# A change to a kernel

A Trainium2 kernel in raw Bass. Each change is traced through the code before it is run; then its result is given, and at the end why.

## The inputs

From the reference program:

~~~python
D_MODEL = 1024
BATCH = 1
SEQ = 1024
DEPTH = 1
CHUNK = 64
POOL_WIDTH = D_MODEL // 2
POOL_WINDOWS = (2, 4, 8, 16)
N_POOL_GROUPS = len(POOL_WINDOWS)
POOL_GROUP = POOL_WIDTH // N_POOL_GROUPS
SB_WIDTH = D_MODEL - POOL_WIDTH
SB_HEAD_DIM = 64
SB_HEADS = SB_WIDTH // SB_HEAD_DIM
Q_BLOCK = 128
D_FF = 4 * D_MODEL
PLE_DIM = 256
IN_WIDTH = POOL_WIDTH + 3 * SB_WIDTH
EPS = 1e-6
MLA_HEADS = 8
MLA_Q_RANK = 384
MLA_KV_RANK = 256
MLA_NOPE = 64
MLA_ROPE = 32
MLA_V = 64
MLA_SCALE = 1.0 / math.sqrt(MLA_NOPE + MLA_ROPE)
ROPE_THETA = 10000.0
FOX_HEADS = 8
FOX_DIM = 64
FOX_SCALE = 1.0 / math.sqrt(FOX_DIM)
D_FF_2 = 2816
CONV_WIDTH = 3
BLOCK_Q = 128
N_ADA = 6
IN_SPLITS = (
    MLA_Q_RANK,
    MLA_KV_RANK,
    MLA_ROPE,
    FOX_HEADS * FOX_DIM,
    FOX_HEADS * FOX_DIM,
    FOX_HEADS * FOX_DIM,
    FOX_HEADS,
    D_MODEL,
    D_MODEL,
)
D_IN = sum(IN_SPLITS)
IN_OFFSETS = tuple(int(v) for v in np.cumsum(IN_SPLITS)[:-1])
_drawn_inputs = setup_inputs
def setup_inputs(seed=0):
    out = dict(first_inputs(seed))
    for name, value in second_inputs(seed + 1).items():
        if name != "x":
            out[name + "_2"] = value
    return out
def setup_inputs(seed=0):
    import zlib
    import numpy as np
    out = dict(_drawn_inputs(seed))
    spreads = {}
    factors = {'g_ple': 3.617,
     'b_ada_2': 8.0,
     'norm_mix_g_2': 8.0,
     'q_norm_g_2': 8.0,
     'w_uq_2': 6.013,
     'kv_norm_g_2': 8.0,
     'b_forget_2': 2.967,
     'norm_ffn_g_2': 3.495,
     'conv_b_2': 23.165}
    for name, (base, spread) in spreads.items():
        noise = np.random.default_rng([zlib.crc32(name.encode()), seed]).standard_normal(out[name].shape)
        drawn = base * np.exp(spread * noise) if base else spread * noise
        out[name] = __import__('jax').numpy.asarray(drawn.astype(out[name].dtype))
    for name, factor in factors.items():
        out[name] = (out[name] * factor).astype(out[name].dtype)
    return out
~~~

## The kernel

This version passes the check below. Parts that the changes do not touch are left out, as marked.

~~~python
from contextlib import ExitStack, contextmanager
import concourse.bass as bass
from concourse import mybir
F32 = mybir.dt.float32
F32R = mybir.dt.float32r
I32 = mybir.dt.int32
ALU = mybir.AluOpType
ACT = mybir.ActivationFunctionType
AX = mybir.AxisListType.X
P = 128
S = 1024
D = 1024
KD = D // P
HALF = 512
# ... lines 15 to 18 left out
HD = 64
# ... lines 20 to 24 left out
W_AT, W_TOTAL = {}, 0
# ... lines 26 to 30 left out
    at = 0
# ... lines 32 to 40 left out
STICK = [(p, c, j) for p in range(4) for c in range(4) for j in range(2 * c + 1, -1, -1)]
STICK_Q = 256
EXP_LN_TABLES = 6
class Flag:
    def __init__(self, sem, base=0):
        self.sem = sem
        self.base = base
    def at(self, n):
        return self.sem, self.base + n
# ... lines 50 to 62 left out
def _program(nc, ctx, wall, wada, x_t, p_t, c_row, cols1, cols2, b_ada, pos, consts, out):
# ... lines 64 to 66 left out
    KB = 1024
    W0 = 16512
    MAIN = W0 + 24 * KB
    TEMP = MAIN + 160 * KB
    SMALL = TEMP + 20 * KB
    def slots(name, first, n, dt=F32, shape=None):
        return nc.alloc_sbuf_tensor_at(name, shape or [P, n, S], dt, offset=MAIN + first * 4 * KB)
    def temp(name, first, n=1, dt=F32, shape=None):
        return nc.alloc_sbuf_tensor_at(name, shape or [P, n, S], dt, offset=TEMP + first * 4 * KB)
# ... lines 76 to 83 left out
    ident = small("ident", P, F32R)
    neg_ones = small("neg_ones", P, F32R)
    neg_tri = small("neg_tri", P, F32R)
    mask = small("mask", P, F32R)
# ... lines 88 to 96 left out
    ps = ctx.enter_context(nc.psum_tensor("ps", [P, 8, HALF], F32))
    def pair(n):
        return ps[:, 2 * n:2 * n + 2, :].rearrange("p b n -> p (b n)")
    def sem(name):
        return ctx.enter_context(nc.semaphore(name))
    w_landed = [sem("w_landed_0"), sem("w_landed_1")]
    w_split = sem("w_split")
    w_used = sem("w_used")
    flags, counted = [], []
    counts = (10, 18)
    def F(name):
        flags.append(Flag(sem(name), START))
        return flags[-1]
# ... lines 110 to 113 left out
    tile_lo = F("tile_lo")
    square_ready = F("square_ready")
    square_added = F("square_added")
    stat_full = F("stat_full")
    mean_ready = F("mean_ready")
    rstd_ready = F("rstd_ready")
    loaded = F("loaded")
    stored = F("stored")
    dve_step = F("dve_step")
    act_step = F("act_step")
    residual_ready = F("residual_ready")
    evac = F("evac")
    z_full, l_done, sp_done, sph_done, spl_done = (F(n) for n in ("z_full", "l_done", "sp_done", "sph_done", "spl_done"))
    sum_done, suml_done, sumh_done = F("sum_done"), F("suml_done"), F("sumh_done")
    c_full, a_done, ah_done, al_done, pv_done = F("c_full"), F("a_done"), F("ah_done"), F("al_done"), F("pv_done")
    o_free, q_split, v_split = F("o_free"), F("q_split"), F("v_split")
    score_full, max_done, exp_done, p_ready = F("score_full"), F("max_done"), F("exp_done"), F("p_ready")
    pos_ready, rope_stored = F("pos_ready"), F("rope_stored")
    acc_zero, emb_ready = F("acc_zero"), F("emb_ready")
    top_done, inverse_done = F("top_done"), F("inverse_done")
    k_in_ready, k_hi, q_hi, v_hi = F("k_in_ready"), F("k_hi"), F("q_hi"), F("v_hi")
    k_split, forget_q = F("k_split"), F("forget_q")
    turn_full, forget_rows = F("turn_full"), [F("forget_rows_0"), F("forget_rows_1")]
    gate_stored = [F("gate_stored_0"), F("gate_stored_1")]
    gates_in = [F("gates_in_0"), F("gates_in_1")]
    ada_landed = [sem("ada_landed_0"), sem("ada_landed_1")]
    x_landed = [sem(f"x_landed_{k}") for k in range(8)]
    cols_landed = sem("cols_landed")
# ... lines 142 to 147 stand in the diff
        load = mybir.InstLoadActFuncSet(name=nc.get_next_instruction_name(), act_func_set_id=EXP_LN_TABLES)
        nc.scalar.add_instruction(load)
    def load_weights(sp, g0, n):
        first, last = g0 + 3, min(g0 + n + 3, W_TOTAL)
        def load(b, slot):
            sp.wait_ge(w_split, 2 * (b - 1))
            sp.dma_start(w_raw[:, slot, :], at_row(wall, b)).then_inc(w_landed[slot], 16)
        pairs = (last - first) // 2
        if pairs > 1:
            with sp.Fori(0, pairs) as i:
                for u in range(2):
                    load(i * 2 + (first + u), (first + u) % 2)
            first += 2 * pairs
        for b in range(first, last):
            load(b, b % 2)
    def split_weights(pool, g0, n):
        first, last = g0 + 1, min(g0 + n + 1, W_TOTAL)
        def split(b, slot, landed):
            pool.wait_ge(w_landed[slot], landed)
            pool.wait_ge(w_used, b + 1)
            nc.gpsimd.tensor_tensor(w_hi[:, slot, :], w_raw[:, slot, :], one.to_broadcast([P, S]),
# ... lines 169 to 172 left out
        pairs = (last - first) // 2
# ... lines 174 to 193 left out
    def use_block(pe, b, slot, nk, per_block, x_hi, x_lo, k0, job, bank_job, ring):
        pe.wait_ge(w_split, b * 2 + 2)
        for m in range(per_block):
            pe.wait_ge(*pair_free.at(job + (m - ring + 1)))
            last = product(pe, slot, m * nk, nk, x_hi, x_lo, k0, 2 * ((bank_job + m) % ring))
            last.then_inc(tile_full.sem if m < per_block - 1 else w_used, 1)
    def first_two(pe, g0, nk, x_hi, x_lo, job, x_flag, x_from=0):
# ... lines 201 to 203 left out
        for k in range(nk):
            pe.wait_ge(*x_flag.at(x_from + k + 1))
            for u in range(2):
# ... lines 207 to 211 left out
                if k == nk - 1:
                    last.then_inc(w_used, 1)
# ... lines 214 to 225 left out
    def wait_tile(eng, b, per_block, m, tiles_before):
        if m == per_block - 1:
            eng.wait_ge(w_used, b + 3)
# ... lines 229 to 248 left out
    def act_squares(act, src, k0, n, added0=0, ready0=0):
# ... lines 250 to 287 left out
    def dve_apply(dve, src, k0, n, gain, lo_out, hi_out, o0, shift=None, done=0):
        def lo(k):
# ... lines 290 to 294 left out
            else:
                nc.vector.scalar_tensor_tensor(
                    out=lo_out[:, o0 + k, :], in0=tmp[:, k % 2, :], scalar=shift(k),
                    in1=hi_out[:, o0 + k, :].bitcast(F32), op0=ALU.add, op1=ALU.subtract
                ).then_inc(tile_lo.sem, 1)
        for k in range(n):
            if k >= 2:
                dve.wait_ge(*tile_lo.at(done + k - 1))
            nc.vector.scalar_tensor_tensor(out=tmp[:, k % 2, :], in0=src[:, k0 + k, :], scalar=gain(k),
                                           in1=rstd[:, 0, :], op0=ALU.mult, op1=ALU.mult
                                           ).then_inc(tile_tmp.sem, 1)
            if k:
                lo(k - 1)
        lo(n - 1)
    def act_apply(act, n, hi_out, o0, shift=None, done=0):
        for k in range(n):
            act.wait_ge(*tile_tmp.at(done + k + 1))
            nc.scalar.activation(hi_out[:, o0 + k, :], tmp[:, k % 2, :], ACT.Identity,
                                 bias=0.0 if shift is None else shift(k)).then_inc(tile_hi.sem, 1)
    res = slots("residual", 16, 8)
# ... lines 315 to 318 left out
    v_tok1 = temp("v_tokens_1", 0, 4, F32, [P, 8, HALF])
    C1, C2 = (lambda name, k: cols[:, COLS1[name] + k:COLS1[name] + k + 1]), \
             (lambda name, k: cols[:, COLS2[name] + k:COLS2[name] + k + 1])
    cst = slots("constants_in", 24, 1, F32, [P, 6, P])
    rstd_col = small("rstd_columns", 8)
# ... lines 324 to 329 stand in the diff
    win = temp("window_sums", 0, 2)
    dif = temp("pool_difference", 3, 2)
    with nc.Block() as block:
        @block.sync
        def _(sp):
            sp.sem_inc(w_used, 2)
            for f in flags:
                sp.sem_inc(f.sem, START)
    G = W_AT["qkvu"]
# ... lines 339 to 344 stand in the diff
                src = wall[TILE_OF[b], :, :]
            elif b == 12:
                src = wall[W_AT["pool"], :, :]
            elif b < 17:
                src = wall[V1:V1 + 4, :, (b - 13) * 256:(b - 12) * 256].rearrange("m p c -> p m c")
                dst = dst.rearrange("p (m c) -> p m c", m=4)
            else:
                src = wall[b, :, :]
            sp.dma_start(dst, src).then_inc(w_landed[b % 2], 16)
        @block.sync
        def _(sp):
            sp.dma_start(cols[:, 0:N_COLS1], cols1).then_inc(cols_landed, 16)
            load_front(sp, 0)
            for k in range(2):
                sp.dma_start(res[:, k, :], x_t[:, k, :]).then_inc(x_landed[k], 16)
            load_front(sp, 1)
            for k in range(2, 8):
                sp.dma_start(res[:, k, :], x_t[:, k, :]).then_inc(x_landed[k], 16)
            sp.dma_start(cst[:, :, :], consts[:, 0:6 * P].rearrange("p (a b) -> p a b", b=P)
                         ).then_inc(loaded.sem, 16)
            sp.dma_start(inv_count[:, :], consts[:, 6 * P:6 * P + 16]).then_inc(loaded.sem, 16)
            sp.dma_start(ada_bias[:, :], b_ada).then_inc(loaded.sem, 16)
# ... lines 367 to 373 stand in the diff
                pool.wait_ge(w_landed[b % 2], 16 * (b // 2 + 1))
                pool.wait_ge(w_used, b + 1)
                nc.gpsimd.tensor_scalar(w_hi[:, b % 2, :], w_raw[:, b % 2, :], 1.0, 1.0, ALU.mult, ALU.mult
                                        ).then_inc(w_split, 1)
                pool.wait_ge(w_split, b * 2 + 1)
                nc.gpsimd.tensor_tensor(w_lo[:, b % 2, :], w_raw[:, b % 2, :],
                                        w_hi[:, b % 2, :].bitcast(F32), ALU.subtract).then_inc(w_split, 1)
        @block.scalar
        def _(act):
            load_exp_ln()
            act.wait_ge(cols_landed, 16)
            for k in range(8):
                act.wait_ge(x_landed[k], 16)
                nc.scalar.activation(x_hi[:, k, :], res[:, k, :], ACT.Identity, scale=C1("g_mix_pre", k)
# ... lines 388 to 390 left out
                nc.scalar.activation(sq[:, k % 2, :], res[:, k, :], ACT.Square).then_inc(square_ready.sem, 1)
# ... lines 392 to 394 left out
            nc.scalar.activation(rstd[:, 0, :], ln_ms[:, 0, :], ACT.Exp, scale=-0.5).then_inc(rstd_ready.sem, 1)
# ... lines 396 to 398 left out
            nc.scalar.activation(rstd_col[:, :], rstd_col[:, :], ACT.Exp, scale=-0.5).then_inc(rstd_ready.sem, 1)
            for b in range(4, 12):
                hi, s = (q1_hi, HD ** -0.5) if b < 8 else (k1_hi, 1.0)
                act.wait_ge(*pair_free.at(b + 1))
                nc.scalar.activation(hi[:, b % 4, :], raw1[:, TILE_OF[b], :], ACT.Identity, scale=s
                                     ).then_inc(qk_hi_done.sem, 1)
                if b < 8:
                    g = b - 4
                    act.wait_ge(*tile_tmp.at(g + 1))
                    nc.scalar.activation(d_hi[:, g, :], dif[:, g % 2, :], ACT.Identity).then_inc(tile_hi.sem, 1)
            for g in range(4):
                if g < 3:
                    act.wait_ge(*tile_full.at(g + 1))
                else:
                    act.wait_ge(w_used, 12 + 3)
                nc.scalar.activation(y_pool[:, g, :], pair((g + 2) % 4), ACT.Identity, scale=C1("pool_scale", g)
                                     ).then_inc(y_pool_done.sem, 1)
            act.wait_ge(*rstd_ready.at(4))
            for t in range(8):
                if t < 7:
                    act.wait_ge(*v_full.at(t + 1))
                else:
                    act.wait_ge(w_used, 16 + 3)
# ... lines 422 to 424 left out
        def _(pe):
# ... lines 426 to 436 left out
            for g in range(4):
# ... lines 438 to 448 left out
                last.then_inc(w_used if g == 3 else tile_full.sem, 1)
            for i in range(4):
                slot = (13 + i) % 2
                pe.wait_ge(w_split, (13 + i) * 2 + 2)
                for t in range(8):
                    if i == 0 and t % 2 == 0:
                        pe.wait_ge(*y_pool_done.at(t // 2 + 1))
# ... lines 456 to 463 left out
                    if t == 7:
                        last.then_inc(w_used, 1)
# ... lines 466 to 468 left out
        def _(dve):
# ... lines 470 to 482 left out
            dve.wait_ge(*loaded.at(48))
# ... lines 484 to 492 left out
            def pool_group(g):
                nonlocal n
                u = raw1[:, U1 + g, :]
                src = u
                dve.wait_ge(*pair_free.at(g + 1))
                for e in range(g + 1):
                    dst = win[:, e % 2, :]
                    w = 1 << e
                    nc.vector.tensor_copy(dst[:, 0:w], src[:, 0:w]).then_inc(dve_step.sem, 1)
# ... lines 502 to 505 left out
                    src = dst
# ... lines 507 to 513 left out
                nc.vector.tensor_tensor(dif[:, g % 2, 0:w], src[:, 0:w], u[:, 0:w], ALU.subtract
# ... lines 515 to 517 left out
                nc.vector.scalar_tensor_tensor(out=dif[:, g % 2, w:S], in0=src[:, w:S], scalar=1.0 / w,
# ... lines 519 to 523 left out
            def low(b):
                hi, lo, s = (q1_hi, q1_lo, HD ** -0.5) if b < 8 else (k1_hi, k1_lo, 1.0)
                dve.wait_ge(*qk_hi_done.at(b - 3))
                nc.vector.scalar_tensor_tensor(out=lo[:, b % 4, :], in0=raw1[:, TILE_OF[b], :], scalar=s,
                                               in1=hi[:, b % 4, :].bitcast(F32), op0=ALU.mult,
                                               op1=ALU.subtract).then_inc(qk_lo_done.sem, 1)
            for b in range(12):
                wait_tile(dve, b, 1, 0, 0)
                nc.vector.tensor_tensor(raw1[:, TILE_OF[b], :], pair(b % 2), rstd[:, 0, :], ALU.mult
                                        ).then_inc(pair_free.sem, 1)
                if b > 4:
                    low(b - 1)
# ... lines 536 to 545 stand in the diff
        act.wait_ge(*o_free.at(n))
        nc.scalar.activation(o_low[:, 0:HALF], ps[HD:P, 6 + c, :], ACT.Copy).then_inc(evac.sem, 1)
    def o_add(dve, n, h, c, o_out, tile):
        dve.wait_ge(*evac.at(n + 1))
        dst = (o_out[h * HD:(h + 1) * HD, bass.ds(tile, 1), c * HALF:(c + 1) * HALF]
# ... lines 551 to 567 stand in the diff
        return STICK[k][2] == 0
    def on_diagonal(k):
        return STICK[k][2] == 2 * STICK[k][1]
    def columns(k):
        return slice(P if first_of_chunk(k) else 0, STICK_Q)
    def chunk_no(k):
        return 4 * STICK[k][0] + STICK[k][1]
    def sums_to(k):
        return sum(not last_of_chunk(n) for n in range(k + 1))
# ... lines 577 to 588 stand in the diff
                act.wait_ge(*z_full.at(k + 1))
                act.wait_ge(*sp_done.at(k - 3))
                nc.scalar.activation(at(e_buf, k), z_bank(k)[:, :, columns(k)], ACT.Exp).then_inc(e_done.sem, 1)
            def log(k):
                act.wait_ge(*e_done.at(k + 1))
                nc.scalar.activation(at(e_buf, k), at(e_buf, k), ACT.Ln, bias=1.0).then_inc(l_done.sem, 1)
# ... lines 595 to 628 stand in the diff
                dve.wait_ge(*l_done.at(k + 1))
                nc.vector.scalar_tensor_tensor(out=at(sp_buf, k), in0=at(e_buf, k), scalar=SOFTPLUS_TOP,
                                               in1=z_bank(k)[:, :, columns(k)], op0=ALU.min, op1=ALU.max
                                               ).then_inc(sp_done.sem, 1)
            def high(k):
                dve.wait_ge(*sp_done.at(k + 1))
                if k >= 4:
                    if last_of_chunk(k - 4):
                        dve.wait_ge(*c_full.at(k - 3))
                    else:
                        dve.wait_ge(*t_done.at(sums_to(k - 4)))
                nc.vector.tensor_copy(at(sph, k), at(sp_buf, k)).then_inc(sph_done.sem, 1)
            def low(k):
                dve.wait_ge(*sph_done.at(k + 1))
                nc.vector.tensor_tensor(at(spl, k), at(sp_buf, k), at(sph, k).bitcast(F32), ALU.subtract
                                        ).then_inc(spl_done.sem, 1)
# ... lines 645 to 695 stand in the diff
                    return
                pe.wait_ge(*t_copied.at(sums_to(k - 1)))
                for n, t in enumerate((sph, spl)):
                    last = nc.tensor.matmul(t_bank()[:, :, columns(k)], neg_ones[:, :], at(t, k),
                                            start=n == 0 and first_of_chunk(k), stop=True, skip_group_check=True)
                last.then_inc(t_done.sem, 1)
            def values(k):
# ... lines 703 to 727 stand in the diff
    G = W_AT["out1"]
    def mix_squares(act, g0, n, sq0):
        for k in range(n):
            wait_tile(act, g0 + k, 1, 0, 0)
            act.wait_ge(*square_added.at(sq0 + k - 1))
            nc.scalar.activation(sq[:, k % 2, :], pair(k % 2), ACT.Square).then_inc(square_ready.sem, 1)
    def mix_evac(dve, n, dst, sq0, added0):
        for k in range(n):
            dve.wait_ge(*square_ready.at(sq0 + k + 1))
            if k:
                dve.wait_ge(*square_added.at(added0 + k))
                nc.vector.tensor_tensor(msq[:, 0, :], msq[:, 0, :], sq[:, k % 2, :], ALU.add
                                        ).then_inc(square_added.sem, 1)
            else:
                nc.vector.tensor_copy(msq[:, 0, :], sq[:, 0, :]).then_inc(square_added.sem, 1)
            nc.vector.tensor_copy(dst[:, k, :], pair(k % 2)).then_inc(pair_free.sem, 1)
# ... lines 744 to 752 stand in the diff
        def _(pool):
            split_weights(pool, G, 8)
        @block.scalar
        def _(act):
            def square(k):
                if k >= 2:
                    act.wait_ge(*stat_full.at(k - 1))
                nc.scalar.activation(sq[:, k % 2, :], o1[:, k, :], ACT.Square).then_inc(square_ready.sem, 1)
            def pool_hi(g):
                nc.scalar.activation(y_hi[:, g, :], y_pool[:, g, :], ACT.Identity).then_inc(tile_hi.sem, 1)
# ... lines 763 to 768 left out
            for k in range(4):
# ... lines 770 to 772 left out
                nc.scalar.activation(hms[:, k % 2, :], hms[:, k % 2, :], ACT.Exp, scale=-0.5
# ... lines 774 to 777 left out
                nc.scalar.activation(y_hi[:, 4 + k, :], o1[:, k, :], ACT.Identity).then_inc(tile_hi.sem, 1)
# ... lines 779 to 781 left out
        def _(pe):
            for k in range(4):
                pe.wait_ge(*square_ready.at(k + 1))
                if k >= 2:
                    pe.wait_ge(*mean_ready.at(k - 1))
                for c in range(2):
                    last = nc.tensor.matmul(ps[:, 4 + 2 * (k % 2) + c, :], head_ones[:, :],
                                            sq[:, k % 2, c * HALF:(c + 1) * HALF], start=True, stop=True)
                last.then_inc(stat_full.sem, 1)
            dense(pe, G, 8, 8, 1, y_hi, y_lo, x_flag=tile_lo)
# ... lines 792 to 827 left out
    G = W_AT["mlp1"]
# ... lines 829 to 841 left out
    with nc.Block() as block:
        @block.sync
        def _(sp):
            sp.wait_ge(*rstd_ready.at(4))
            sp.wait_ge(*tile_tmp.at(8))
            sp.dma_start(c_act[:, 0, :], c_row).then_inc(loaded.sem, 16)
# ... lines 848 to 853 left out
            first = G + 3
# ... lines 855 to 871 left out
        def _(pool):
            split_weights(pool, G, 64)
        @block.scalar
        def _(act):
# ... lines 876 to 892 left out
            act.wait_ge(*loaded.at(16))
# ... lines 894 to 925 left out
        def _(dve):
# ... lines 927 to 945 left out
            def add_down(b, full, at):
                for u in range(2):
                    for m in range(4):
                        wait_tile(dve, b + u, 4, m, full + 3 * u)
                        nc.vector.tensor_tensor(acc[:, 4 * u + m, :], acc[:, 4 * u + m, :], pair((m + at) % 4),
                                                ALU.add).then_inc(pair_free.sem, 1)
# ... lines 952 to 971 left out
            nc.vector.tensor_tensor(ada[:, :], ada[:, :], ada_bias[:, :], ALU.add).then_inc(ada_read.sem, 1)
# ... lines 973 to 984 left out
    with nc.Block() as block:
        @block.sync
        def _(sp):
            sp.dma_start(p_raw[:, :, :], p_t).then_inc(loaded.sem, 16)
            load_weights(sp, GP, 10)
        @block.gpsimd
        def _(pool):
            split_weights(pool, GP, 10)
        @block.scalar
        def _(act):
            act_squares(act, acc, 0, 8)
            act.wait_ge(*loaded.at(16))
            for k in range(2):
                nc.scalar.activation(p_hi[:, k, :], p_raw[:, k, :], ACT.Identity).then_inc(tile_hi.sem, 1)
            act_rstd(act, 1)
            for k in range(8):
                act.wait_ge(*residual_ready.at(k + 1))
                nc.scalar.activation(x_hi[:, k, :], res[:, k, :], ACT.Identity).then_inc(tile_hi.sem, 1)
# ... lines 1003 to 1019 left out
        def _(pe):
            pe_sum_squares(pe, 8)
            pe.wait_ge(*tile_lo.at(2))
            for u in range(2):
                use_block(pe, GP + u, (GP + u) % 2, 2, 4, p_hi, p_lo, 0, 4 * u, 0, 2)
            first_two(pe, GG, 8, x_hi, x_lo, 8, tile_lo, 2)
            pe_stat(pe, 15)
            dense(pe, GG + 2, 6, 8, 1, x_hi, x_lo, job0=10)
        @block.vector
        def _(dve):
# ... lines 1030 to 1035 left out
            def add_square(k, src, flag, done, added):
# ... lines 1037 to 1041 left out
                else:
                    nc.vector.tensor_copy(msq[:, 0, :], src[:, 0, :]).then_inc(square_added.sem, 1)
# ... lines 1044 to 1092 left out
    G = W_AT["in2"]
# ... lines 1094 to 1100 left out
    with nc.Block() as block:
        @block.sync
        def _(sp):
            sp.dma_start(cols[:, 0:N_COLS2], cols2).then_inc(loaded.sem, 16)
            sp.dma_start(residual_dram, res[:, :, :]).then_inc(stored.sem, 16)
            load_weights(sp, G, 34)
        @block.gpsimd
        def _(pool):
            split_weights(pool, G, 34)
# ... lines 1110 to 1134 left out
        def _(pe):
            pe_stat(pe, 0)
            dense(pe, G, 34, 8, 1, x_hi, x_lo, x_flag=tile_lo)
        @block.vector
        def _(dve):
            dve.wait_ge(*loaded.at(16))
# ... lines 1141 to 1200 left out
        return sum(1 for m, _ in GROUPS if m < n)
# ... lines 1202 to 1206 left out
        last = [m for m in range(-STEPS, n) if prob_slot(m % STEPS) == prob_slot(n % STEPS)][-1]
# ... lines 1208 to 1214 left out
    def softmax_attention(block, scale, prob, vs, act_split, dve_split, pe_ready, operands, o_out, o_tile):
# ... lines 1216 to 1242 left out
        def _(act):
# ... lines 1244 to 1250 left out
            def hi(p, n):
# ... lines 1252 to 1258 left out
            def output(p, n):
                for k in due(n, 1):
                    act.wait_ge(*pv_done.at(p * 4 + (k + 1)))
                    o_copy(act, p * 4 + k, k % 2)
# ... lines 1263 to 1268 left out
        def _(pe):
            def scores(p, n):
# ... lines 1271 to 1275 left out
                for c in range((w + HALF - 1) // HALF):
                    ks = slice(c * HALF, min(w, (c + 1) * HALF))
                    dst = ps[:, 2 * (n % 2) + c, 0:ks.stop - ks.start]
# ... lines 1279 to 1295 left out
            def values(p, n):
                for k in due(n, 0):
                    h, c = k // 2, k % 2
                    hi, lo = (pt_hi, pt_lo) if c else (pt0_hi, pt0_lo)
# ... lines 1300 to 1302 left out
                    pe.wait_ge(*o_free.at(p * 4 + (k - 1)))
# ... lines 1304 to 1312 left out
        def _(dve):
# ... lines 1314 to 1326 left out
            def lo(p, n):
                hi, low = turned_out(n)
                for q, (m, g) in enumerate(GROUPS):
                    if m == n:
                        a, b = 4 * g, min(4 * g + 4, block_of(n) + 1)
                        dve.wait_ge(*tile_hi.at(p * NG + (q + 1)))
                        cs = slice((block_of(n) % 4) * P, (block_of(n) % 4 + 1) * P)
# ... lines 1334 to 1336 left out
            def output(p, n):
                for k in due(n, 1):
                    o_add(dve, p * 4 + k, k // 2, k % 2, o_out, o_tile(p))
# ... lines 1340 to 1360 left out
    with nc.Block() as block:
        @block.sync
        def _(sp):
            sp.dma_start(mask_in[:, :], consts[:, 5 * P:6 * P]).then_inc(loaded.sem, 16)
        @block.scalar
        def _(act):
            load_exp_ln()
            act.wait_ge(*dve_step.at(2))
            nc.scalar.activation(f_l[fr, 0, :], f_x[fr, 0, :], ACT.Abs).then_inc(act_step.sem, 1)
            act.wait_ge(*act_step.at(1))
            nc.scalar.activation(f_l[fr, 0, :], f_l[fr, 0, :], ACT.Exp, scale=-1.0).then_inc(act_step.sem, 1)
            act.wait_ge(*act_step.at(2))
            nc.scalar.activation(f_l[fr, 0, :], f_l[fr, 0, :], ACT.Ln, bias=1.0).then_inc(act_step.sem, 1)
        @block.tensor
        def _(pe):
            for m in range(4):
                if m >= 2:
                    pe.wait_ge(*evac.at(m - 1))
                for b in range(8):
                    last = nc.tensor.transpose(ps[:, 2 * (m % 2) + b // 4, (b % 4) * P:(b % 4 + 1) * P],
                                               raw2[:, FV + m, b * P:(b + 1) * P], ident_f)
                last.then_inc(turn_full.sem, 1)
        @block.vector
        def _(dve):
# ... lines 1385 to 1396 left out
            dve.wait_ge(*loaded.at(16))
# ... lines 1398 to 1421 left out
    with nc.Block() as block:
        @block.sync
        def _(sp):
            for p in range(4):
                for h in range(2):
                    row = p * 2 + (HD + h)
                    for dst, flag, heads, rows in ((k_rest[h], forget_rows[h], 2, ((0, 2), (1, 3))),
                                                   (q_rest, forget_q, 1, ((2, 0), (3, 1)))):
                        if 2 * p + h >= heads:
                            sp.wait_ge(*score_full.at(p * STEPS + 8 * (h - heads + 1)))
                        for at, src in rows:
                            sp.dma_start(dst[HD + at:HD + at + 1, :].bitcast(F32),
                                         f_rows[row:row + 1, src, :].bitcast(F32)).then_inc(flag.sem, 16)
        def act_split(act, p, n):
# ... lines 1436 to 1444 left out
            if q is not None:
# ... lines 1446 to 1448 left out
                for dst in (q_both[h * HD:(h + 1) * HD, :], q_rest[0:HD, :]):
                    nc.scalar.activation(dst, at_tile(raw2[h * HD:(h + 1) * HD, :, :], m + FQ), ACT.Copy,
                                         scale=HD ** -0.5).then_inc(q_hi.sem, 1)
            if n == 0:
                act.wait_ge(*pv_done.at(p * 4))
                nc.scalar.activation(vs2[:, :, :, 0:HD], v_pair(v_tok2, p), ACT.Copy).then_inc(v_hi.sem, 1)
# ... lines 1455 to 1499 left out
    with nc.Block() as block:
        @block.sync
        def _(sp):
            sp.dma_start(rope[:, :, :], rope_dram).then_inc(loaded.sem, 16)
            load_weights(sp, GQ, 6)
        @block.gpsimd
        def _(pool):
            split_weights(pool, GQ, 6)
        @block.scalar
        def _(act):
            act_squares(act, raw2, CQ, 3)
            act_rstd(act, 1)
            act_apply(act, 3, cx_hi, 0)
            act.wait_ge(*tile_lo.at(3))
            for k in range(2):
                nc.scalar.activation(sq[:, k, :], raw2[:, CKV + k, :], ACT.Square).then_inc(square_ready.sem, 1)
            act_rstd(act, 2)
            act_apply(act, 2, cx_hi, 3, done=3)
            for h in range(8):
                wait_tile(act, GQ + h // 2, 2, h % 2, h // 2)
                nc.scalar.activation(qm[0:HD, h, :], pair(h % 2)[0:HD, :], ACT.Copy).then_inc(act_step.sem, 1)
        @block.tensor
        def _(pe):
            pe_stat(pe, 3)
            pe_stat(pe, 5)
            dense(pe, GQ, 4, 3, 2, cx_hi, cx_lo, x_flag=tile_lo)
            pe.wait_ge(*tile_lo.at(5))
            for u in range(2):
                use_block(pe, GK + u, (GK + u) % 2, 2, 4, cx_hi, cx_lo, 3, 8 + 4 * u, 0, 2)
            for m in range(4):
                pe.wait_ge(*pair_free.at(16 + m - 1))
                for b in range(8):
                    last = nc.tensor.transpose(ps[:, 2 * (m % 2) + b // 4, (b % 4) * P:(b % 4 + 1) * P],
                                               vt[:, m, b * P:(b + 1) * P], ident_f)
                last.then_inc(turn_full.sem, 1)
        @block.vector
        def _(dve):
# ... lines 1537 to 1545 left out
            dve.wait_ge(*loaded.at(16))
# ... lines 1547 to 1583 left out
        def _(act):
            act.wait_ge(*dve_step.at(3))
            for h in range(2):
                nc.scalar.activation(m_kh[h][HD:HD + ROPE, 0, :], r_k[HD:HD + ROPE, 0, :], ACT.Identity
                                     ).then_inc(act_step.sem, 1)
        @block.vector
        def _(dve):
            rows = slice(HD, HD + ROPE)
            nc.vector.tensor_tensor(r_k[rows, 0, :], raw2[0:ROPE, KRF, :], rope_cos[0:ROPE, 0, :], ALU.mult
                                    ).then_inc(dve_step.sem, 1)
            nc.vector.tensor_tensor(k_in[rows, 0, :], raw2[ROPE:2 * ROPE, KRF, :], rope_sin[ROPE:2 * ROPE, 0, :],
                                    ALU.mult).then_inc(dve_step.sem, 1)
            dve.wait_ge(*dve_step.at(2))
            nc.vector.tensor_tensor(r_k[rows, 0, :], r_k[rows, 0, :], k_in[rows, 0, :], ALU.add
                                    ).then_inc(dve_step.sem, 1)
            for h in range(2):
                dve.wait_ge(*act_step.at(h + 1))
                nc.vector.tensor_tensor(m_kl[h][rows, 0, :], r_k[rows, 0, :], m_kh[h][rows, 0, :].bitcast(F32),
                                        ALU.subtract).then_inc(dve_step.sem, 1)
    act_step.close(2)
    dve_step.close(5)
    with nc.Block() as block:
        def act_split3(act, p, n):
            k, q = heads_due(p, n)
            if k is not None and not (isinstance(p, int) and p == 3 and n == 11):
# ... lines 1609 to 1615 left out
                nc.scalar.activation(m_kh[h][0:HD, 0, :], k_in[0:HD, 0, :], ACT.Copy).then_inc(k_hi.sem, 1)
# ... lines 1617 to 1622 left out
            if n == 0:
                act.wait_ge(*pv_done.at(p * 4))
                nc.scalar.activation(vs3[:, :, :, 0:HD], v_pair(v_tok3, p), ACT.Copy).then_inc(v_hi.sem, 1)
        def dve_split3(dve, p, n):
            k, q = heads_due(p, n)
            if k is not None and not (isinstance(p, int) and p == 3 and n == 11):
                m, h = k
                dve.wait_ge(*k_hi.at(m * 2 + (h + 1)))
                nc.vector.tensor_tensor(m_kl[h][0:HD, 0, :], k_in[0:HD, 0, :],
                                        m_kh[h][0:HD, 0, :].bitcast(F32), ALU.subtract).then_inc(k_split.sem, 1)
# ... lines 1633 to 1658 left out
    G = W_AT["o2"]
# ... lines 1660 to 1664 left out
    with nc.Block() as block:
        @block.sync
        def _(sp):
            sp.wait_ge(*tile_lo.at(4))
            for i in range(2):
                load_gates(sp, i)
            load_weights(sp, G, 8)
        @block.gpsimd
        def _(pool):
            split_weights(pool, G, 8)
        @block.scalar
        def _(act):
            for k in range(4):
                nc.scalar.activation(om_hi[:, k, :], qm[:, 2 * k, :], ACT.Identity).then_inc(tile_hi.sem, 1)
            for k in range(4):
                nc.scalar.activation(of_hi[:, k, :], raw2[:, FQ + k, :], ACT.Identity).then_inc(tile_hi.sem, 1)
            for m in range(8):
                act.wait_ge(*tile_tmp.at(m + 1))
                nc.scalar.activation(y2_hi[:, m, :], y_t[:, m % 2, :], ACT.Identity).then_inc(tile_hi.sem, 1)
                if m in (1, 3):
                    load_gates(act, 2 + m // 2)
        @block.tensor
        def _(pe):
            pe.wait_ge(*tile_lo.at(8))
            for i in range(4):
                for q, (a, b) in enumerate(((om_hi, om_lo), (of_hi, of_lo))):
                    use_block(pe, G + 2 * i + q, (G + q) % 2, 4, 2, a, b, 0, 4 * i + 2 * q, 2 * q, 4)
        @block.vector
        def _(dve):
            for k in range(8):
                dve.wait_ge(*tile_hi.at(k + 1))
                src, hi, lo = ((qm[:, 2 * k, :], om_hi, om_lo) if k < 4 else
# ... lines 1697 to 1720 left out
    G = W_AT["out2"]
    with nc.Block() as block:
        @block.sync
        def _(sp):
            sp.dma_start(res2[:, :, :], residual_dram).then_inc(loaded.sem, 16)
            load_weights(sp, G, 8)
            sp.wait_ge(*loaded.at(16))
        @block.gpsimd
        def _(pool):
            split_weights(pool, G, 8)
        @block.tensor
        def _(pe):
            dense(pe, G, 8, 8, 1, y2_hi, y2_lo)
        @block.scalar
        def _(act):
            for k in range(8):
                act.wait_ge(*pair_free.at(k + 1))
                if k >= 2:
                    act.wait_ge(*square_added.at(k - 1))
                nc.scalar.activation(sq[:, k % 2, :], res2[:, k, :], ACT.Square).then_inc(square_ready.sem, 1)
        @block.vector
        def _(dve):
# ... lines 1743 to 1750 left out
            dve.wait_ge(*loaded.at(16))
# ... lines 1752 to 1765 left out
    G = W_AT["mlp2"]
# ... lines 1767 to 1769 left out
    with nc.Block() as block:
        @block.sync
        def _(sp):
            load_weights(sp, G, 66)
        @block.gpsimd
        def _(pool):
            split_weights(pool, G, 66)
# ... lines 1777 to 1837 left out
        def _(dve):
# ... lines 1839 to 1846 left out
            def hidden(b, buf, tile0, n):
                for t in range(2):
                    for half in range(2):
                        dve.wait_ge(*evac.at(n * 2 + (2 * t + half + 1)))
                        y, z = conv_y[:, half, :], pair(2 * t + half)
                        nc.vector.scalar_tensor_tensor(
                            out=y[:, 1:S], in0=z[:, 0:S - 1],
                            scalar=at_col(tile0 + (t + conv_col("conv1", half, 0))), in1=y[:, 1:S],
                            op0=ALU.mult, op1=ALU.add).then_inc(dve_step.sem, 1)
                        dve.wait_ge(*pair_free_up(n, t, half))
                        nc.vector.scalar_tensor_tensor(
                            out=y[:, 2:S], in0=z[:, 0:S - 2],
                            scalar=at_col(tile0 + (t + conv_col("conv0", half, 0))), in1=y[:, 2:S],
                            op0=ALU.mult, op1=ALU.add).then_inc(pair_free.sem, 1)
# ... lines 1861 to 1883 left out
        def _(act):
            act_square_residual(act, res2, 0, 0)
            act_rstd(act, 1)
        @block.tensor
        def _(pe):
            pe_sum_squares(pe, 8)
        @block.vector
        def _(dve):
            for k in range(8):
                nc.vector.scalar_tensor_tensor(out=res2[:, k, :], in0=acc2[:, k, :], scalar=ada_col(5, k),
                                               in1=res2[:, k, :], op0=ALU.mult, op1=ALU.add
                                               ).then_inc(residual_ready.sem, 1)
            dve_mean(dve, 1, -1.0 / D)
            dve.wait_ge(*rstd_ready.at(2))
            for k in range(8):
                nc.vector.scalar_tensor_tensor(out=final[:, k, :], in0=res2[:, k, :],
                                               scalar=C2("norm_final", k), in1=rstd[:, 0, :],
                                               op0=ALU.mult, op1=ALU.mult).then_inc(tile_tmp.sem, 1)
        @block.sync
        def _(sp):
            for k in range(8):
                sp.wait_ge(*tile_tmp.at(k + 1))
                sp.dma_start(out[:, k, :], final[:, k, :]).then_inc(stored.sem, 16)
            sp.wait_ge(*stored.at(128))
def kernel(**inputs):
# ... lines 1909 to 1980 left out
    x_t = a["x"][0].T.reshape(KD, P, S).transpose(1, 0, 2)
# ... lines 1982 to 1996 left out
~~~

## The check

Each version is built for the chip and then run in the instruction-level simulator with its race detector on. The run must end, and the outputs must be finite and agree with the reference within bounds. A version can fail by a data race, a semaphore race, a deadlock, NaN or inf, wrong values, a read of memory that it has not written, or a refusal by the build. The simulator fills memory that was never written with NaN and refuses most reads of bytes that still belong to an earlier tile. The race detector takes semaphore waits and drains, with what follows from them, as order. Queue order serves between TensorE's matmuls and transposes, except in the row-tile case below; on another engine it does not order a compute instruction's write after an earlier compute instruction's read, whatever the distance. It also counts as data races, when nothing orders them, two engines on one PSUM bank and 32-partition quadrant, reads included; two matmuls from different row tiles of one tiling mode into one bank and quadrant; and two Pool instructions in which different Q7 cores both read or both write the same 16 partitions, the cores being counted from each operand's start partition. A wait on an engine's compute instruction covers its earlier compute instructions. Most reads of SBUF or PSUM bytes last written under another tensor's name are refused, padding included.

## Change 1, to the kernel above

~~~diff
--- before.py
+++ after.py
@@ -142,6 +142,7 @@
     v_full, v_copied = F("v_full"), F("v_copied")
     qk_hi_done, qk_lo_done = F("qk_hi_done"), F("qk_lo_done")
     e_done, t_done, t_copied, t_added = (F(n) for n in ("e_done", "t_done", "t_copied", "t_added"))
+    t_zeroed, q_spread, q_zeroed = F("t_zeroed"), F("q_spread"), F("q_zeroed")
     y_pool_done = F("y_pool_done")
     ada_used, ada_full, ada_read = F("ada_used"), F("ada_full"), F("ada_read")
     def load_exp_ln():
@@ -324,6 +325,8 @@
     y_hi, y_lo = x_hi, x_lo
     q1_hi, q1_lo = slots("stick_q_hi", 16, 4, F32R), slots("stick_q_lo", 24, 4, F32R)
     k1_hi, k1_lo = slots("stick_k_hi", 36, 4, F32R), slots("stick_k_lo", 28, 4, F32R)
+    q_wide = [tuple(slots(f"stick_q_{part}_{n}", first + 2 * i, 2, F32R, [P, 4, 2, STICK_Q])
+                    for i, part in enumerate(("hi", "lo"))) for n, first in enumerate((32, 12))]
     y_pool = slots("pool_out", 20, 4)
     d_hi = slots("pool_d_hi", 20, 4, F32R)
     d_lo = slots("pool_d_lo", 32, 4, F32R)
@@ -339,6 +342,12 @@
     TILE_OF = [U1 + m for m in range(4)] + [Q1 + m for m in range(4)] + [K1 + m for m in range(4)]
     V_BANK = [(t + 4) % 8 for t in range(8)]
     with nc.Block() as block:
+        def spread_q(sp, p):
+            for src, dst in zip((q1_hi, q1_lo), q_wide[p % 2]):
+                for h in range(2):
+                    r = slice(h * HD, (h + 1) * HD)
+                    sp.dma_start(dst[r, :, h, :].bitcast(F32), src[r, p, :].bitcast(F32).rearrange("q (c n) -> q c n", c=4)
+                                 ).then_inc(q_spread.sem, 16)
         def load_front(sp, b):
             dst = w_raw[:, b % 2, :]
             if b < 12:
@@ -367,7 +376,11 @@
             for b in range(2, 20):
                 sp.wait_ge(w_split, 2 * (b - 1))
                 load_front(sp, b)
+                if b == 16:
+                    sp.wait_ge(*q_zeroed.at(2))
+                    spread_q(sp, 0)
             sp.wait_ge(*loaded.at(48))
+            sp.wait_ge(*q_spread.at(64))
         @block.gpsimd
         def _(pool):
             for b in range(18):
@@ -536,10 +549,13 @@
                 if 4 <= b < 8:
                     pool_group(b - 4)
             low(11)
+            dve.wait_ge(w_used, 12 + 3)
+            for t in q_wide[0]:
+                nc.vector.memset(t[:, :, :, :].bitcast(F32), 0.0).then_inc(q_zeroed.sem, 1)
     for f, n in ((square_ready, 8), (square_added, 8), (stat_full, 2), (mean_ready, 2), (rstd_ready, 4),
                  (tile_tmp, 4), (tile_hi, 12), (tile_lo, 12), (pair_free, 12), (loaded, 48),
                  (dve_step, 5 + 2 * (1 + 2 + 3 + 4) + 8), (v_full, 7), (v_copied, 8), (tile_full, 3),
-                 (y_pool_done, 4), (qk_hi_done, 8), (qk_lo_done, 8)):
+                 (y_pool_done, 4), (qk_hi_done, 8), (qk_lo_done, 8), (q_zeroed, 2)):
         f.close(n)
     o_low = temp("stick_o_low", 4, 1, F32, [HD, HALF])
     def o_copy(act, n, c):
@@ -551,17 +567,21 @@
                .rearrange("q o n -> q (o n)"))
         nc.vector.tensor_tensor(dst, ps[0:HD, 6 + c, :], o_low[:, 0:HALF], ALU.add
                                 ).then_inc(o_free.sem, 1)
-    def stick_ring(name, first, dt=F32):
-        return slots(name, first, 2, dt, [P, 4, 2, STICK_Q])
-    e_buf = stick_ring("stick_l", 0)
-    sp_buf = stick_ring("stick_sp", 2)
+    ring_at = [MAIN]
+    def stick_ring(name, n, dt=F32):
+        at = ring_at[0]
+        ring_at[0] += n * 2 * STICK_Q * 4
+        assert ring_at[0] <= MAIN + 12 * 4 * KB
+        return nc.alloc_sbuf_tensor_at(name, [P, n, 2, STICK_Q], dt, offset=at)
+    e_buf = stick_ring("stick_l", 4)
+    sp_buf = stick_ring("stick_sp", 3)
     sph = stick_ring("stick_sp_hi", 4, F32R)
-    spl = stick_ring("stick_sp_lo", 6, F32R)
-    a_buf = stick_ring("stick_a", 8)
-    t_sb = slots("stick_later", 10, 1, F32, [P, 2, 2, STICK_Q])
-    o1 = slots("stick_o", 12, 4)
+    spl = stick_ring("stick_sp_lo", 4, F32R)
+    a_buf = stick_ring("stick_a", 4)
+    t_sb = stick_ring("stick_later", 3)
+    o1 = slots("stick_o", 16, 4)
     NS = len(STICK)
-    Z_RING, T_BANK, O_BANK = 3, 6, 7
+    Z_RING, T_BANK, O_BANK = 5, 5, 6
     def first_of_chunk(k):
         return STICK[k][2] == 2 * STICK[k][1] + 1
     def last_of_chunk(k):
@@ -577,12 +597,33 @@
     def adds_to(k):
         return sum(not first_of_chunk(n) for n in range(k + 1))
     def z_bank(k):
-        return ps[:, 2 * (k % Z_RING):2 * (k % Z_RING) + 2, 0:STICK_Q]
+        return ps[:, k % Z_RING, :].rearrange("p (h n) -> p h n", h=2)
+    def last_of_pair(p):
+        return sum(STICK[k][0] <= p for k in range(NS))
+    def freed(k):
+        if k < 0:
+            return a_done.at(0)
+        return a_done.at(k + 1) if first_of_chunk(k) else t_added.at(adds_to(k))
+    def later_of(k):
+        return t_sb[:, 2 if first_of_chunk(k) else k % 2, :, :]
     def t_bank():
         return ps[:, T_BANK, :].rearrange("p (h n) -> p h n", h=2)
     def at(buf, k, cs=None):
-        return buf[:, k % 4, :, cs or columns(k)]
+        return buf[:, k % buf.shape[1], :, cs or columns(k)]
     with nc.Block() as block:
+        @block.sync
+        def _(sp):
+            for p in range(1, 4):
+                if p == 1:
+                    sp.wait_ge(*q_zeroed.at(2))
+                else:
+                    sp.wait_ge(*z_full.at(last_of_pair(p - 2)))
+                spread_q(sp, p)
+            sp.wait_ge(*q_spread.at(256))
+        @block.gpsimd
+        def _(pool):
+            for t in q_wide[1]:
+                nc.gpsimd.memset(t[:, :, :, :].bitcast(F32), 0.0).then_inc(q_zeroed.sem, 1)
         @block.scalar
         def _(act):
             def exp(k):
@@ -595,34 +636,28 @@
             def copy_later(k):
                 if last_of_chunk(k):
                     return
-                n = sums_to(k)
-                act.wait_ge(*t_done.at(n))
-                act.wait_ge(*t_added.at(n - 2))
-                nc.scalar.activation(t_sb[:, n % 2, :, columns(k)], t_bank()[:, :, columns(k)], ACT.Identity
+                act.wait_ge(*t_done.at(sums_to(k)))
+                act.wait_ge(*t_added.at(adds_to(k - 1)))
+                nc.scalar.activation(later_of(k)[:, :, columns(k)], t_bank()[:, :, columns(k)], ACT.Identity
                                      ).then_inc(t_copied.sem, 1)
             def probability(k):
                 if first_of_chunk(k):
                     act.wait_ge(*c_full.at(k + 1))
                     act.wait_ge(*pv_done.at(k - 3))
                     nc.scalar.activation(at(a_buf, k), z_bank(k)[:, :, columns(k)], ACT.Exp).then_inc(a_done.sem, 1)
-                elif on_diagonal(k):
-                    new, old = slice(0, P), slice(P, STICK_Q)
-                    act.wait_ge(*t_added.at(adds_to(k)))
-                    nc.scalar.activation(at(a_buf, k, new), z_bank(k)[:, :, new], ACT.Exp)
-                    nc.scalar.activation(at(a_buf, k, old), at(a_buf, k, old), ACT.Exp).then_inc(a_done.sem, 1)
                 else:
                     act.wait_ge(*t_added.at(adds_to(k)))
                     nc.scalar.activation(at(a_buf, k), at(a_buf, k), ACT.Exp).then_inc(a_done.sem, 1)
             load_exp_ln()
-            for i in range(-3, NS):
+            for i in range(-3, NS + 1):
                 if 0 <= i + 2 < NS:
                     log(i + 2)
-                if i >= 0:
-                    probability(i)
+                if i >= 1:
+                    probability(i - 1)
+                if 0 <= i < NS:
+                    copy_later(i)
                 if i + 3 < NS:
                     exp(i + 3)
-                if 0 <= i + 1 < NS:
-                    copy_later(i + 1)
         @block.vector
         def _(dve):
             def softplus(k):
@@ -645,51 +680,50 @@
             def add_later(k):
                 if first_of_chunk(k):
                     return
-                cs = slice(P, STICK_Q) if on_diagonal(k) else columns(k)
                 dve.wait_ge(*c_full.at(k + 1))
                 dve.wait_ge(*t_copied.at(sums_to(k - 1)))
                 dve.wait_ge(*pv_done.at(k - 3))
-                nc.vector.tensor_tensor(at(a_buf, k, cs), z_bank(k)[:, :, cs], t_sb[:, sums_to(k - 1) % 2, :, cs],
-                                        ALU.add).then_inc(t_added.sem, 1)
+                nc.vector.tensor_tensor(at(a_buf, k), z_bank(k)[:, :, columns(k)], later_of(k - 1), ALU.add
+                                        ).then_inc(t_added.sem, 1)
             def output(k):
                 p, c, _ = STICK[k]
                 dve.wait_ge(*pv_done.at(k + 1))
-                nc.vector.tensor_copy(o1[:, p, c * STICK_Q:(c + 1) * STICK_Q], ps[:, O_BANK, 0:STICK_Q]
+                nc.vector.tensor_copy(o1[:, p, c * STICK_Q:(c + 1) * STICK_Q], ps[:, O_BANK + chunk_no(k) % 2, 0:STICK_Q]
                                       ).then_inc(o_free.sem, 1)
-            for i in range(-2, NS + 1):
+            nc.vector.memset(t_sb[:, 2, :, 0:P], 0.0).then_inc(t_zeroed.sem, 1)
+            dve.wait_ge(*t_zeroed.at(1))
+            for i in range(-2, NS + 3):
+                if 0 <= i < NS:
+                    add_later(i)
                 if 0 <= i + 2 < NS:
                     softplus(i + 2)
-                if i >= 1 and last_of_chunk(i - 1):
-                    output(i - 1)
-                if 0 <= i + 1 < NS:
-                    add_later(i + 1)
-                if 0 <= i + 2 < NS:
                     high(i + 2)
                     low(i + 2)
+                if i >= 3 and last_of_chunk(i - 3):
+                    output(i - 3)
         @block.tensor
         def _(pe):
             def scores(k):
                 p, c, j = STICK[k]
                 ks = slice(j * P, (j + 1) * P)
-                cs = columns(k)
-                qs = slice(c * STICK_Q + cs.start, (c + 1) * STICK_Q)
-                pe.wait_ge(*a_done.at(k - Z_RING + 1))
-                for n, (a, b) in enumerate(((k1_hi, q1_hi), (k1_hi, q1_lo), (k1_lo, q1_hi))):
-                    for h in range(2):
-                        r = slice(h * HD, (h + 1) * HD)
-                        last = nc.tensor.matmul(z_bank(k)[:, h, cs], a[r, p, ks], b[r, p, qs],
-                                                start=n == 0, stop=n == 2, skip_group_check=True)
+                q_hi2, q_lo2 = q_wide[p % 2]
+                if k == 0 or STICK[k - 1][0] < p:
+                    pe.wait_ge(*q_spread.at(64 * (p + 1)))
+                pe.wait_ge(*freed(k - Z_RING))
+                for n, (a, b) in enumerate(((k1_hi, q_hi2), (k1_hi, q_lo2), (k1_lo, q_hi2))):
+                    last = nc.tensor.matmul(z_bank(k)[:, :, columns(k)], a[:, p, ks], b[:, c, :, columns(k)],
+                                            start=n == 0, stop=n == 2, skip_group_check=True)
                     if n == 0 and j >= 2 * c:
-                        for h in range(2):
-                            nc.tensor.matmul(z_bank(k)[:, h, cs.start:cs.start + P], ident[:, :], mask[:, :],
-                                             start=False, stop=False, skip_group_check=True)
+                        cs = columns(k).start
+                        nc.tensor.matmul(z_bank(k)[:, :, cs:cs + P], ident[:, :],
+                                         mask[:, :].unsqueeze(1).to_broadcast([P, 2, P]),
+                                         start=False, stop=False, skip_group_check=True)
                 last.then_inc(z_full.sem, 1)
             def sum_block(k):
                 pe.wait_ge(*spl_done.at(k + 1))
                 for n, t in enumerate((sph, spl)):
-                    for h in range(2):
-                        last = nc.tensor.matmul(z_bank(k)[:, h, columns(k)], neg_tri[:, :], at(t, k)[:, h, :],
-                                                start=False, stop=n == 1, skip_group_check=True)
+                    last = nc.tensor.matmul(z_bank(k)[:, :, columns(k)], neg_tri[:, :], at(t, k),
+                                            start=False, stop=n == 1, skip_group_check=True)
                 last.then_inc(c_full.sem, 1)
             def sum_later(k):
                 if last_of_chunk(k):
@@ -703,25 +737,25 @@
                 p, c, j = STICK[k]
                 pe.wait_ge(*a_done.at(k + 1))
                 if first_of_chunk(k):
-                    pe.wait_ge(*o_free.at(chunk_no(k)))
+                    pe.wait_ge(*o_free.at(chunk_no(k) - 1))
                 for h in range(2):
                     r = slice(h * HD, (h + 1) * HD)
-                    last = nc.tensor.matmul(ps[r, O_BANK, columns(k)],
+                    last = nc.tensor.matmul(ps[r, O_BANK + chunk_no(k) % 2, columns(k)],
                                             v_tok1[:, j, (2 * p + h) * HD:(2 * p + h + 1) * HD],
                                             a_buf[:, k % 4, h, columns(k)], start=first_of_chunk(k),
                                             stop=last_of_chunk(k), skip_group_check=True)
                 last.then_inc(pv_done.sem, 1)
-            for i in range(-3, NS + 1):
-                if 0 <= i - 1:
-                    values(i - 1)
-                if 0 <= i + 3 < NS:
-                    scores(i + 3)
+            for i in range(-3, NS + 2):
                 if 0 <= i + 1 < NS:
                     sum_block(i + 1)
                     sum_later(i + 1)
+                if i + 3 < NS:
+                    scores(i + 3)
+                if 0 <= i - 2:
+                    values(i - 2)
     for f, n in ((z_full, NS), (e_done, NS), (l_done, NS), (sp_done, NS), (sph_done, NS), (spl_done, NS),
                  (c_full, NS), (t_done, sums_to(NS - 1)), (t_copied, sums_to(NS - 1)), (t_added, adds_to(NS - 1)), (a_done, NS), (pv_done, NS),
-                 (o_free, 16)):
+                 (o_free, 16), (t_zeroed, 1), (q_spread, 256), (q_zeroed, 2)):
         f.close(n)
     mix = slots("mix", 24, 8)
     hms = temp("head_mean_square", 2, 2)
@@ -744,9 +778,9 @@
     with nc.Block() as block:
         @block.sync
         def _(sp):
-            sp.dma_start(res[:, 0:4, :], x_t[:, 0:4, :]).then_inc(loaded.sem, 16)
-            sp.wait_ge(*tile_lo.at(4))
-            sp.dma_start(res[:, 4:8, :], x_t[:, 4:8, :]).then_inc(loaded.sem, 16)
+            sp.wait_ge(*tile_lo.at(8))
+            for h in range(2):
+                sp.dma_start(res[:, 4 * h:4 * h + 4, :], x_t[:, 4 * h:4 * h + 4, :]).then_inc(loaded.sem, 16)
             load_weights(sp, G, 8)
             sp.wait_ge(*loaded.at(32))
         @block.gpsimd
~~~

### Trace

1. The hunks in diff order.
 - Flags `t_zeroed`, `q_spread`, `q_zeroed` are added.
 - `q_wide` adds four `[P, 4, 2, 256]` F32R tensors, two slots each: set 0 in slots 32-35, set 1 in slots 12-15.
 - `spread_q` adds four DMAs per pair p, each adding 16 to `q_spread`. SP runs pair 0 after front load 16 and waits for 64 at the end.
 - DVE zeroes set 0 at the end of the front block, and `q_zeroed` is closed with 2.
 - The rings are repacked to 4, 3, 4, 4, 4, 3 entries. `o1` moves to slots 16-19. Z ring is five single banks 0-4, T bank is 5, O banks are 6 and 7.
 - The stick block gains an SP stream (pairs 1-3) and Pool memsets of set 1.
 - ACT, DVE and PE loops are rescheduled. `on_diagonal` special cases give way to a zeroed part of `t_sb` slot 2. Score matmuls contract over 128 rows and cover both heads.
 - Close counts change. The later block reloads `res` after `tile_lo.at(8)`.

2. Space. One ring entry is 2*256*4 = 2048 bytes. The rings hold 4+3+4+4+4+3 = 22 entries, 45056 bytes, below the asserted 49152. Set 1 starts at slot 12, exactly the asserted bound. `q1_hi` holds 16-19, `q1_lo` 24-27, `k1_lo` 28-31, set 0 32-35, `k1_hi` 36-39. Only `o1` and `q1_hi` coincide, taken up in step 9.

3. Is set 0 zeroed while `d_lo` (slots 32-35) is still read? DVE waits `w_used` for 15. The count starts at 2, so block 12, the pool product, has finished. SP then waits `q_zeroed.at(2)`. That DVE point also covers every `low`, and `low(11)` waited `qk_hi_done.at(8)`, so both sources of pair 0 exist. SP stalls after load 16, while the awaited PE work ends at block 12, so no cycle forms. Each head's DMA fills its own 64 rows and the other 64 stay zero, so contracting over 128 rows gives the same score.

4. Trips of the stick loops. STICK has 2+4+6+8 = 20 entries per pair, NS = 80. In trip i, PE does `sum_block(i+1)`, `sum_later(i+1)`, `scores(i+3)`, `values(i-2)`.
 - i = -3: `scores(0)` only, with `freed(-5)` = `a_done.at(0)`.
 - i = 10: `sum_later(11)` returns, because 11 is the last of its chunk (6..11). `scores(13)` waits `freed(8)` = `t_added.at(adds_to(8))`, from DVE trip 8. `values(8)` waits `a_done.at(9)`, from ACT trip 9.
 - i = 81: `values(79)`; DVE trip 82 performs `output(79)`.
 For a continuing sum, `sum_later(i+1)` needs `copy_later(i)`, in ACT trip i, which needs `sum_later(i)` from PE trip i-1 and `add_later(i-1)` from DVE trip i-1. Every dependency leads to an earlier trip or an earlier item of the trip. No deadlock.

5. Does five-bank reuse collide? `scores(5)` writes bank 0 after `freed(0)`. Entry 0 starts a chunk, so this is `a_done.at(1)`; `probability(0)` waited `c_full.at(1)`, which followed `spl_done.at(1)` and thus softplus and exp. For other entries `t_added` comes from the last reader, which waited `c_full`. Bank 5 alternates through `t_done` and `t_copied`. O banks: the first value of chunk n waits `o_free.at(n-1)`, so output n-2, the previous user of that bank, is finished. These close.

6. Do the later sums remain correct? `copy_later(0)` writes slot 2, columns 128-255; columns 0-127 were zeroed and DVE waited `t_zeroed`. `add_later(1)` reads all 256 as intended. `copy_later(1)` is not executed because entry 1 ends its chunk; `copy_later(3)` fills slot 1 for `add_later(4)`. Before a slot is rewritten, `t_added.at(adds_to(k-1))` covers its last reader. The T bank's columns 0-127 are first reached by entry 3 with `start` false, after entry 2's `start` cleared the bank's bits, so they are overwritten, as the Trainium skill's PSUM page describes.

7. `sp_buf` has only three entries. Does DVE's `softplus(k)` overwrite while `low(k-3)` reads? Queue order does not help here. For k = 3, `add_later(1)` precedes it and waits `c_full.at(2)`; `sum_block(1)` waited `spl_done.at(2)`, covering `low(0)`. For k = 4, entry 2 starts a chunk and its add returns, but the earlier `add_later(1)` already covered `low(1)`. Every chunk has at least two entries, so the pattern holds.

8. Score operands. `b[:, c, :, columns(k)]` is at most 512 moving columns and fits one bank. The mask broadcast `[P, 2, P]` repeats a source, and adds both heads' diagonal masks in the bank begun by the first product. Legal by the bank rule.

9. The stick SP stream:
 `sp.wait_ge(*q_zeroed.at(2))` then spread 1;
 `sp.wait_ge(*z_full.at(last_of_pair(p - 2)))` then spread 2 and spread 3.
 Values: spread 2 waits `z_full` 20, spread 3 waits 40. PE waits `q_spread.at(64 * (p + 1))`: 128 before `scores(20)`, 192 before `scores(40)`, 256 before `scores(60)`.
 Set reuse is guarded: `z_full` 20 covers every PE read of set 0. `o1` tile p replaces `q1_hi` tile p only after pair p's scores, provided the `q_spread` wait really proves spread p landed.

10. Does it? Can spread 2 start before spread 1 has landed? Pair 0 ends with `scores(19)`, whose increment gives `z_full` = 20. The wait for 128 belongs to `scores(20)`, after that increment. SP itself has no `q_spread` wait between spreads 1, 2 and 3; its only one in this block is 256 at the end. Thus `z_full` 20 proves nothing about spread 1.

11. Both spreads can be in flight on one semaphore. With `q_spread` at 64 from pair 0, spread 1 might have contributed 48 plus part of its fourth DMA, while spread 2's early engine completions supply the rest to 128. The Trainium skill's DMA page ("DMA: Bandwidth & Descriptors") states exactly this for two DMAs sharing a semaphore, and that completion is not FIFO even per issuing engine. PE could then read set 1 with a missing part. The wait for 192 repeats the fault: spread 3 starts after `z_full` 40 from `scores(39)`, before PE waits 192 at `scores(40)`.

12. Could an indirect path order it? The `z_full` 20 chain goes back through `freed(14)`, ACT and DVE work of pair 0, and set 0 only. None touches `q_spread` beyond 64. The kernel elsewhere keeps separate `x_landed[k]` semaphores for loads it waits for one by one, and `load` reaches a slot's semaphore again only after `w_split` proved its previous landing. The spread has neither protection.

13. Remaining places. Pool memsets both start at partition 0, so the cores match, and `q_zeroed.at(2)` precedes spread 1. `q_spread` closes at 4*64 = 256. The `res` reload covers slots 16-23, both `o1` and `y_pool`; waiting for all eight `tile_lo` fits, and its total remains 32. The matching `lo` lines are left out.

14. Ranking. Geometry, rings, banks and arithmetic close. The one open place is structural: the waits for 128 and 192 can be met by another pair's DMA increments. Long simulated slack makes the actual values likely right, but the ordering check does not depend on slack. The forecast is a semaphore race on `q_spread`; the data race on `q_wide` would only be its consequence.

Verdict before the run: it fails with a semaphore race (chance of passing: 22 in 100).

### Result

The version failed with a semaphore race.

~~~text
SemaphoreRace: PE (I-3341) waits for semaphore $179 q_spread >= 132, which can be met by SP (I-1457) (incremented it to 84), SP (I-1458) (incremented it to 100), SP (I-1459) (incremented it to 116), SP (I-1460) (incremented it to 132) and also by SP (I-1462) (incremented it to 148), SP (I-1463) (incremented it to 164), SP (I-1464) (incremented it to 180), SP (I-1465) (incremented it to 196): on hardware the wait may pass after either.
~~~

## Trying a fix

Steps 10 and 11 found it. The PE wait for 132 is `q_spread.at(128)` with START 4: I-1457 to I-1460 are spread 1, I-1462 to I-1465 spread 2. SP must wait for each spread before issuing the next; this also mends 192.

~~~diff
--- before.py
+++ after.py
@@ -620,5 +620,5 @@
                     sp.wait_ge(*z_full.at(last_of_pair(p - 2)))
                 spread_q(sp, p)
-            sp.wait_ge(*q_spread.at(256))
+                sp.wait_ge(*q_spread.at(64 * (p + 1)))
         @block.gpsimd
         def _(pool):
~~~

The wait moves into the loop, so SP issues spread 2 only after 128 and spread 3 only after 192; the last trip still waits for 256. Later increments are then ordered after those that PE counts. The new waits depend only on DMAs already issued, so no cycle forms, and close counts and space stay the same. The remaining risk is a second fault in the rescheduled loops or at a left-out line that the race message hid. Chance of passing: 85 in 100.

The patched version passed the check.

The pass confirms that the race on `q_spread` is gone and that no second fault stood behind it in the check; the patched version was not run on a chip. The patch cures the fault. It gives up only the overlap of one spread's landing with the issue of the next. One flag per pair would order PE's waits without that; no run tested it.

## Why change 1 failed

The deciding rule is on the Trainium skill's page "DMA: Bandwidth & Descriptors": an intermediate count of a semaphore shared by DMAs in flight together does not show whose data has landed. A later increment is safe only if it is ordered after the wait, or after the increments that the wait counts.

Before the change there was no spread and no such wait: PE read `q1_hi` and `q1_lo` directly, and ACT and DVE had written them in the front block.

The result on a chip could be wrong. The page reports early engine completions of a later DMA filling the count while earlier data was stale. PE could then read incomplete query tiles (not run).

The trace in hindsight. One clause of step 9 is false, without effect on the forecast: `o1` tile p is not written only after all of pair p's scores, since `output(1)` runs in DVE trip 4 and does not wait for all the scores of the pair's later chunks. What protects `q1_hi` tile p, once that wait proves the landing as in the patched version, is PE's `q_spread` wait before the pair's first scores, because only spread p still reads that tile. Steps 10 and 11 decided it. The same fault at 192, named in step 11, is not in the message; the patched version guards it with `64 * (p + 1)`, 192 at p = 2. Since that version differs only in where SP waits on `q_spread`, its pass supports the closures of ring reuse, T bank, O banks and deadlock in the checker. The `tile_lo` point in step 13 rested partly on left-out lines. "Long simulated slack" in step 14 was a guess that the forecast did not need.

To carry over. When successive groups of DMAs add to one semaphore and a consumer waits for an intermediate total, check that the next group's increments are ordered after the consumer's wait, or after all the increments which that wait counts; an issuer's wait for the previous group's full total gives the second. A wait on the consumer's earlier progress gives neither if it can be met before the consumer's wait for that group and says nothing about that group's landing.
